# Deferred softmax normalisation in both attention branches, a reordered seven-product output projection, and staged preparation of the FFN input blocks

A Trainium2 kernel in Tile, reviewed for correctness before it was run.

## The reference

~~~python
import math
import jax, jax.numpy as jnp
from jax import lax
import numpy as np
D_MODEL = 1024
BATCH = 1
SEQ = 1024
DEPTH = 1
CHUNK = 64
HEAD_DIM = 64
EPS = 1e-6
ROPE_THETA = 10000.0
A_HEADS = 4
A_LEFT_CHUNKS = 8
A_BAND = (A_LEFT_CHUNKS + 1) * CHUNK
REL_CLIP = 128
B_HEADS = 4
IDX_HEADS = 4
IDX_DIM = 64
TOPK_MAX = 256
Q_BLOCK = 128
C_WIDTH = 512
C_BLOCKS = 8
C_BLOCK_DIM = C_WIDTH // C_BLOCKS
C_CONV = 4
LRU_C = 8.0
N_BRANCH = 3
A_WIDTH = A_HEADS * HEAD_DIM
B_WIDTH = B_HEADS * HEAD_DIM
MIX_WIDTH = A_WIDTH + B_WIDTH + C_WIDTH
D_FF = -(-8 * D_MODEL // (3 * 256)) * 256
IN_SPLITS = (A_WIDTH, A_WIDTH, A_WIDTH,
             B_WIDTH, B_WIDTH, B_WIDTH,
             IDX_HEADS * IDX_DIM, IDX_DIM, IDX_HEADS,
             C_WIDTH, C_WIDTH,
             N_BRANCH * D_MODEL)
D_IN = sum(IN_SPLITS)
kernel_name = "hybrid_chunk_attn_dsa_rglru_gated"
def rms_norm(x, g):
    x32 = x.astype(jnp.float32)
    y = x32 * lax.rsqrt(jnp.mean(x32 * x32, axis=-1, keepdims=True) + EPS)
    return (y * g.astype(jnp.float32)).astype(x.dtype)
def rope_tables(seq):
    pos = jnp.arange(seq, dtype=jnp.float32)
    inv = 1.0 / (ROPE_THETA ** (jnp.arange(0, HEAD_DIM, 2, dtype=jnp.float32) / HEAD_DIM))
    ang = pos[:, None] * inv[None, :]
    ang = jnp.concatenate([ang, ang], axis=-1)
    return jnp.cos(ang), jnp.sin(ang)
def apply_rope(x, cos, sin):
    shape = (cos.shape[0],) + (1,) * (x.ndim - 3) + (cos.shape[1],)
    c, s = cos.reshape(shape), sin.reshape(shape)
    x32 = x.astype(jnp.float32)
    x1, x2 = jnp.split(x32, 2, axis=-1)
    rot = jnp.concatenate([-x2, x1], axis=-1)
    return (x32 * c + rot * s).astype(x.dtype)
def split_cols(z):
    offs, acc = [], 0
    for w in IN_SPLITS[:-1]:
        acc += w
        offs.append(acc)
    return jnp.split(z, offs, axis=-1)
def chunk_relpos_attention(q, k, v, rel_bias, rel_idx):
    b, s, h, d = q.shape
    n_c = s // CHUNK
    qc = q.reshape(b, n_c, CHUNK, h, d)
    pad = ((0, 0), (A_LEFT_CHUNKS, 0), (0, 0), (0, 0), (0, 0))
    kp = jnp.pad(k.reshape(b, n_c, CHUNK, h, d), pad)
    vp = jnp.pad(v.reshape(b, n_c, CHUNK, h, d), pad)
    kb = jnp.concatenate([kp[:, j:j + n_c] for j in range(A_LEFT_CHUNKS + 1)], axis=2)
    vb = jnp.concatenate([vp[:, j:j + n_c] for j in range(A_LEFT_CHUNKS + 1)], axis=2)
    sc = jnp.einsum('bcqhd,bckhd->bhcqk', qc, kb).astype(jnp.float32) * (d ** -0.5)
    bias = rel_bias.astype(jnp.float32)[:, rel_idx]
    sc = sc + bias[:, None]
    key_chunk = jnp.arange(n_c)[:, None] - A_LEFT_CHUNKS + jnp.arange(A_BAND)[None, :] // CHUNK
    valid = key_chunk >= 0
    sc = jnp.where(valid[None, None, :, None, :], sc, -jnp.inf)
    p = jax.nn.softmax(sc, axis=-1).astype(v.dtype)
    o = jnp.einsum('bhcqk,bckhd->bcqhd', p, vb)
    return o.reshape(b, s, h * d)
def indexer_sparse_attention(q, k, v, qi, ki, wi):
    b, s, h, d = q.shape
    topk = min(TOPK_MAX, s // 4)
    n_blk = s // Q_BLOCK
    key_chunk = jnp.arange(s) // CHUNK
    bidx = jnp.arange(b)[:, None, None]
    scale = d ** -0.5
    def to_blocks(t):
        return jnp.moveaxis(t.reshape((b, n_blk, Q_BLOCK) + t.shape[2:]), 1, 0)
    def block(args):
        blk, qb, qib, wib = args
        q_chunk = (blk * Q_BLOCK + jnp.arange(Q_BLOCK)) // CHUNK
        admissible = key_chunk[None, :] <= q_chunk[:, None]
        dots = jnp.einsum('bqhe,bse->bqhs', qib, ki).astype(jnp.float32)
        score = jnp.einsum('bqhs,bqh->bqs', jax.nn.relu(dots), wib.astype(jnp.float32))
        score = jnp.where(admissible[None], score, -jnp.inf)
        _, idx = lax.top_k(score, topk)
        sel_valid = (idx // CHUNK) <= q_chunk[None, :, None]
        ks = k[bidx, idx]
        vs = v[bidx, idx]
        att = jnp.einsum('bqhd,bqkhd->bhqk', qb, ks).astype(jnp.float32) * scale
        att = jnp.where(sel_valid[:, None], att, -jnp.inf)
        p = jax.nn.softmax(att, axis=-1).astype(v.dtype)
        return jnp.einsum('bhqk,bqkhd->bqhd', p, vs)
    out = lax.map(block, (jnp.arange(n_blk), to_blocks(q), to_blocks(qi), to_blocks(wi)))
    return jnp.moveaxis(out, 0, 1).reshape(b, s, h * d)
def rglru_branch(xc, yc, conv_w, conv_b, wa, ba, wx, bx, lam):
    b, s, c = xc.shape
    xp = jnp.pad(xc, ((0, 0), (C_CONV - 1, 0), (0, 0)))
    u = conv_b + sum(xp[:, j:j + s] * conv_w[j] for j in range(C_CONV))
    ub = u.reshape(b, s, C_BLOCKS, C_BLOCK_DIM)
    r = jax.nn.sigmoid(jnp.einsum('bsgi,gij->bsgj', ub, wa).reshape(b, s, c) + ba)
    i = jax.nn.sigmoid(jnp.einsum('bsgi,gij->bsgj', ub, wx).reshape(b, s, c) + bx)
    log_a = -LRU_C * r.astype(jnp.float32) * jax.nn.softplus(-lam.astype(jnp.float32))
    a = jnp.exp(log_a)
    gated_in = jnp.sqrt(-jnp.expm1(2.0 * log_a)) * (i * u).astype(jnp.float32)
    def combine(left, right):
        a1, b1 = left
        a2, b2 = right
        return a1 * a2, a2 * b1 + b2
    _, hs = lax.associative_scan(combine, (a, gated_in), axis=1)
    return hs.astype(xc.dtype) * jax.nn.gelu(yc)
def setup_inputs(seed: int = 0) -> dict:
    key = jax.random.key(seed)
    ks = jax.random.split(key, 20)
    f32 = jnp.float32
    nrm = lambda k, shp: jax.random.normal(k, shp, f32)
    x = nrm(ks[0], (BATCH, SEQ, D_MODEL))
    g_mix = 1.0 + 0.02 * nrm(ks[1], (DEPTH, D_MODEL))
    w_in = nrm(ks[2], (DEPTH, D_MODEL, D_IN)) * D_MODEL ** -0.5
    qk_gain_a = 1.0 + 0.02 * nrm(ks[3], (DEPTH, 2, HEAD_DIM))
    rel_bias = 0.1 * nrm(ks[4], (DEPTH, A_HEADS, 2 * REL_CLIP + 1))
    qk_gain_b = 1.0 + 0.02 * nrm(ks[5], (DEPTH, 2, HEAD_DIM))
    g_idx_k = 1.0 + 0.02 * nrm(ks[6], (DEPTH, IDX_DIM))
    conv_w = nrm(ks[7], (DEPTH, C_CONV, C_WIDTH)) * C_CONV ** -0.5
    conv_b = 0.01 * nrm(ks[8], (DEPTH, C_WIDTH))
    lru_wa = nrm(ks[9], (DEPTH, C_BLOCKS, C_BLOCK_DIM, C_BLOCK_DIM)) * C_BLOCK_DIM ** -0.5
    lru_ba = 0.01 * nrm(ks[10], (DEPTH, C_WIDTH))
    lru_wx = nrm(ks[11], (DEPTH, C_BLOCKS, C_BLOCK_DIM, C_BLOCK_DIM)) * C_BLOCK_DIM ** -0.5
    lru_bx = 0.01 * nrm(ks[12], (DEPTH, C_WIDTH))
    a_c = jax.random.uniform(ks[13], (DEPTH, C_WIDTH), f32, 0.9, 0.999)
    a0 = a_c ** (1.0 / LRU_C)
    lru_lambda = jnp.log(a0) - jnp.log1p(-a0)
    b_gate = 0.01 * nrm(ks[14], (DEPTH, N_BRANCH * D_MODEL))
    row_scale = jnp.concatenate([jnp.full((A_WIDTH,), A_WIDTH ** -0.5, f32),
                                 jnp.full((B_WIDTH,), B_WIDTH ** -0.5, f32),
                                 jnp.full((C_WIDTH,), C_WIDTH ** -0.5, f32)])
    w_branch = nrm(ks[15], (DEPTH, MIX_WIDTH, D_MODEL)) * row_scale[None, :, None]
    w_out = nrm(ks[16], (DEPTH, D_MODEL, D_MODEL)) * D_MODEL ** -0.5
    g_ffn = 1.0 + 0.02 * nrm(ks[17], (DEPTH, D_MODEL))
    w_ffn_in = nrm(ks[18], (DEPTH, D_MODEL, 2 * D_FF)) * D_MODEL ** -0.5
    w_ffn_out = nrm(ks[19], (DEPTH, D_FF, D_MODEL)) * D_FF ** -0.5
    return {"x": x, "g_mix": g_mix, "w_in": w_in, "qk_gain_a": qk_gain_a, "rel_bias": rel_bias,
            "qk_gain_b": qk_gain_b, "g_idx_k": g_idx_k, "conv_w": conv_w, "conv_b": conv_b,
            "lru_wa": lru_wa, "lru_ba": lru_ba, "lru_wx": lru_wx, "lru_bx": lru_bx,
            "lru_lambda": lru_lambda, "b_gate": b_gate, "w_branch": w_branch, "w_out": w_out,
            "g_ffn": g_ffn, "w_ffn_in": w_ffn_in, "w_ffn_out": w_ffn_out}
def reference(x, g_mix, w_in, qk_gain_a, rel_bias, qk_gain_b, g_idx_k, conv_w, conv_b,
              lru_wa, lru_ba, lru_wx, lru_bx, lru_lambda, b_gate, w_branch, w_out,
              g_ffn, w_ffn_in, w_ffn_out):
    b, s, _ = x.shape
    cos, sin = rope_tables(s)
    q_in_band = A_LEFT_CHUNKS * CHUNK + jnp.arange(CHUNK)
    rel_idx = jnp.clip(q_in_band[:, None] - jnp.arange(A_BAND)[None, :], -REL_CLIP, REL_CLIP) + REL_CLIP
    for l in range(DEPTH):
        h = rms_norm(x, g_mix[l])
        z = h @ w_in[l]
        aq, ak, av, bq, bk, bv, iq, ik, iw, cx, cy, gt = split_cols(z)
        hd = lambda t, n: t.reshape(b, s, n, HEAD_DIM)
        y_a = chunk_relpos_attention(rms_norm(hd(aq, A_HEADS), qk_gain_a[l, 0]),
                                     rms_norm(hd(ak, A_HEADS), qk_gain_a[l, 1]),
                                     hd(av, A_HEADS), rel_bias[l], rel_idx)
        q_b = apply_rope(rms_norm(hd(bq, B_HEADS), qk_gain_b[l, 0]), cos, sin)
        k_b = apply_rope(rms_norm(hd(bk, B_HEADS), qk_gain_b[l, 1]), cos, sin)
        q_i = apply_rope(iq.reshape(b, s, IDX_HEADS, IDX_DIM), cos, sin)
        k_i = apply_rope(rms_norm(ik, g_idx_k[l]), cos, sin)
        w_i = iw * (IDX_HEADS ** -0.5 * IDX_DIM ** -0.5)
        y_b = indexer_sparse_attention(q_b, k_b, hd(bv, B_HEADS), q_i, k_i, w_i)
        y_c = rglru_branch(cx, cy, conv_w[l], conv_b[l], lru_wa[l], lru_ba[l],
                           lru_wx[l], lru_bx[l], lru_lambda[l])
        gates = jax.nn.sigmoid(gt + b_gate[l]).reshape(b, s, N_BRANCH, D_MODEL)
        wb = w_branch[l]
        merged = (gates[:, :, 0] * (y_a @ wb[:A_WIDTH])
                  + gates[:, :, 1] * (y_b @ wb[A_WIDTH:A_WIDTH + B_WIDTH])
                  + gates[:, :, 2] * (y_c @ wb[A_WIDTH + B_WIDTH:]))
        x = x + merged @ w_out[l]
        gu = rms_norm(x, g_ffn[l]) @ w_ffn_in[l]
        g_, u_ = jnp.split(gu, 2, axis=-1)
        x = x + (jax.nn.silu(g_) * u_) @ w_ffn_out[l]
    return x
_drawn_inputs = setup_inputs
def setup_inputs(seed=0):
    import zlib
    import numpy as np
    out = dict(_drawn_inputs(seed))
    spreads = {}
    factors = {'g_mix': 4.817,
     'qk_gain_a': 8.0,
     'rel_bias': 8.0,
     'qk_gain_b': 8.0,
     'g_idx_k': 8.0,
     'conv_b': 2.882,
     'lru_ba': 40.019,
     'lru_bx': 39.357,
     'b_gate': 26.327,
     'g_ffn': 11.352}
    for name, (base, spread) in spreads.items():
        noise = np.random.default_rng([zlib.crc32(name.encode()), seed]).standard_normal(out[name].shape)
        drawn = base * np.exp(spread * noise) if base else spread * noise
        out[name] = __import__('jax').numpy.asarray(drawn.astype(out[name].dtype))
    for name, factor in factors.items():
        out[name] = (out[name] * factor).astype(out[name].dtype)
    return out
~~~

## The kernel before

This version passed the check below.

Parts that the change does not touch are left out, as marked.

~~~python
from contextlib import ExitStack
import numpy as np
import concourse.bass as bass
import concourse.tile as tile
from concourse import mybir
from concourse._compat import with_exitstack
from concourse.masks import make_identity
F32 = mybir.dt.float32
F32R = mybir.dt.float32r
I32 = mybir.dt.int32
BF16 = mybir.dt.bfloat16
AF = mybir.ActivationFunctionType
OP = mybir.AluOpType
AX = mybir.AxisListType
PSUM = bass.MemoryType.PSUM
T = 1024
D = 1024
NT = 8
KD = 8
DFF = 2816
NF = DFF // 128
EPS = 1e-6
BIG = 1.0e30
TOPK = 256
BATCH = ((0, 1), (1, 1), (2, 2), (4, 2), (6, 2))
AHEAD = 4
NSLOT = 50
NRING = 7
NPAIR = 6
TILES = ((6, 3, 2, 4), (7, 5, 4))
YL = 3
ORDER = ("KAAGKKKAKKAKAKKKKKKAGGGAKKKKAYAKGGAGAKKKKKKKAKKKAZ"
         "AAAKKGKGZKKKKBCBGBCBCBCBBBZBBFBFBGGBBBBTTWFFWWFFWWW")
COL_AQ, COL_AK, COL_AV = 0, 256, 512
COL_BQ, COL_BK, COL_BV = 768, 1024, 1280
COL_IDX = 1536
COL_CX, COL_CY, COL_GT = 1860, 2372, 2884
SMALL = [("g_mix", 8), ("g_ffn", 8), ("conv_w", 16), ("conv_b", 4), ("bax", 8), ("lam", 4),
# ... lines 39 to 43 left out
NSMALL = _o
class Slots:
# ... lines 46 to 52 left out
    def get(self, shape=(128, 1024), dtype=F32, name="w"):
# ... lines 54 to 56 left out
        t = self.pool.tile(list(shape), dtype, name=f"{name}_{self.n}", tag=f"s{i}", padded_shape=None)
# ... lines 58 to 64 left out
def hybrid_kernel(ctx: ExitStack, tc: tile.TileContext, x, xt, small, cs, bias_a, lru_w, w_idx, w_zg, w_c, w_g, w_b,
                  w_o, w_fi, w_fo, out):
    nc = tc.nc
    V, S, G, PE = nc.vector, nc.scalar, nc.gpsimd, nc.tensor
    const = ctx.enter_context(tc.tile_pool(name="const", bufs=1))
    arena = ctx.enter_context(tc.tile_pool(name="arena", bufs=1))
    dram = ctx.enter_context(tc.tile_pool(name="dram", bufs=1, space=bass.MemoryType.DRAM))
    sl = Slots(arena, range(NRING, NSLOT))
    ring = Slots(arena, range(NRING))
    ident = const.tile([128, 128], F32, name="ident")
    make_identity(nc, ident)
    sm = const.tile([128, NSMALL], F32, name="sm")
    y_dram = [dram.tile([128, T], F32, name=f"yd{n}") for n in range(8)]
    def smc(name, j=0, n=1):
        o, _ = SMALL_OFF[name]
        return sm[:, o + j:o + j + n]
    def split(raw, hi, lo, eng=None):
        S.activation(hi, raw, AF.Copy)
        (eng or V).tensor_tensor(lo, raw, hi.bitcast(F32), op=OP.subtract)
    def load_split(src, shape, name, sl=None, pin=False):
        sl = ring if sl is None else sl
        raw = sl.get(shape, F32, name + "r")
# ... lines 87 to 93 left out
        return hi, lo
    def mm3(o, lh, ll, rh, rl, first, last, **kw):
        PE.matmul(o, lhsT=lh, rhs=rh, start=first, stop=False, **kw)
        PE.matmul(o, lhsT=lh, rhs=rl, start=False, stop=False, **kw)
        PE.matmul(o, lhsT=ll, rhs=rh, start=False, stop=last, **kw)
    mhalf = const.tile([128, 16], F32, name="mhalf")
    V.memset(mhalf, -0.5)
    def rsqrt(dst, src, n, scale):
        v = const.tile([128, n], F32, name="rs_v", tag=f"rsv{n}", bufs=2)
        G.tensor_scalar(v, src, scale, EPS, op0=OP.mult, op1=OP.add)
        G.tensor_tensor(dst, v, mhalf[:, 0:n], op=OP.pow)
    ps = tc.tile_pool(name="ps", bufs=1, space=PSUM)
    psum = ps.__enter__()
    def gbank(shape=(128, 512)):
        return psum.tile(list(shape), F32, name="G", tag="G", bufs=2)
    def sbank(shape=(128, 1024)):
        return psum.tile(list(shape), F32, name="S", tag="S", bufs=2)
    def tbank(shape=(128, 512)):
        return psum.tile(list(shape), F32, name="T", tag="T", bufs=2)
    ss_x = const.tile([128, NT], F32, name="ss_x")
    rs_x = const.tile([128, NT], F32, name="rs_x")
# ... lines 115 to 169 left out
    LO, HI = slice(0, 64), slice(64, 128)
    def stack(p, e, o, scale=None):
        for dst, own, other in ((e, LO, HI), (o, HI, LO)):
            if scale is None:
                S.activation(dst[own], p[own], AF.Copy)
                V.tensor_sub(dst[other], p[own], dst[own].bitcast(F32))
            else:
                S.activation(dst[own], p[own], AF.Copy, scale=scale[own])
                V.scalar_tensor_tensor(dst[other], p[own], scale[own], dst[own].bitcast(F32), op0=OP.mult,
                                       op1=OP.subtract)
    def both(p, kh, kl, scale=None):
        for e, own in enumerate((LO, HI)):
            for half in (LO, HI):
# ... lines 183 to 201 left out
    iw = const.tile([128, NT, 4], F32, name="iw")
    qi = [sl.get((128, T), F32R, "qi") for _ in range(4)]
    kih, kil = sl.get((128, T), F32R, "kih"), sl.get((128, T), F32R, "kil")
    for g in range(2):
# ... lines 206 to 223 left out
        ssk = const.tile([128, 4], F32, name="ssk", bufs=2)
        V.tensor_reduce(ssk, sq, axis=AX.X, op=OP.add)
        rsk = const.tile([128, 4], F32, name="rsk", bufs=2)
# ... lines 227 to 275 left out
    def z_mm(ws, p, t):
        for k in range(KD):
            hh, hl = hT[k]
            wh, wl = ws[k // 4]
            mm3(p, hh[:, 128 * t:128 * t + 128], hl[:, 128 * t:128 * t + 128], wh[:, k % 4], wl[:, k % 4],
                k == 0, k == KD - 1)
    def z_batch(ws, g, name):
        z = sl.get((128, 4, 4, 64), F32, name)
        for a in range(2):
# ... lines 285 to 287 left out
            S.activation(z[:, 2 * a:2 * a + 2].rearrange("p t h d -> p (t h d)"), p.rearrange("p t c -> p (t c)"),
                         AF.Copy)
        return z
    def head_rstd(z):
        sq = sl.get((128, 16, 64), F32, "sq")
        S.activation(sq, z.rearrange("p t h d -> p (t h) d"), AF.Square)
        s16 = const.tile([128, 16], F32, name="s16", bufs=2)
        V.tensor_reduce(s16, sq, axis=AX.X, op=OP.add)
        r16 = const.tile([128, 16], F32, name="r16", bufs=2)
        rsqrt(r16, s16, 16, 1.0 / 64)
        sl.free(sq)
        V.tensor_mul(z.rearrange("p t h d -> p (t h) d"), z.rearrange("p t h d -> p (t h) d"),
                     r16[:, :, None].to_broadcast([128, 16, 64]))
    def to_stack(zs, sq, sk):
        q, kh, kl = ([sl.get((128, T), F32R, n) for _ in range(2)] for n in ("qs", "kh", "kl"))
        for g, z in enumerate(zs):
            c = slice(512 * g, 512 * g + 512)
            for half in range(2):
                pt = tbank((128, 4, 128))
                for j in range(4):
                    PE.transpose(pt[:, j], z[:, j, 2 * half:2 * half + 2].rearrange("p h d -> p (h d)"), ident)
                p = pt.rearrange("p a b -> p (a b)")
                if half == 0:
                    stack(p, q[0][:, c], q[1][:, c], sq)
                else:
                    both(p, [a[:, c] for a in kh], [a[:, c] for a in kl], sk)
            sl.free(z)
        return q, kh, kl
    def done(ws):
        for wh, wl in ws:
            ring.free(wh, wl)
    ga8 = const.tile([128, 1], F32, name="ga8")
    V.tensor_scalar(ga8, smc("ga", 0), 0.125, None, op0=OP.mult)
    def qk_A(gi):
        ws = z_group(gi)
        r = []
        for g in range(2):
            z = z_batch(ws, g, "zA")
            head_rstd(z)
            r.append(z)
        done(ws)
        return r
    def v_group(gi):
        ws = z_group(gi)
        r = [z_batch(ws, g, "v") for g in range(2)]
        done(ws)
        return r
    zA = [qk_A(0)]
    vA = v_group(2)
    def steps_zA():
        zA.append(qk_A(1))
        yield
    def attention(i, b0, pr, qk, v, mask, yT, isB=False):
        nb = i + 1 - b0
        w = nb * 128
        q, kh, kl = qk
        PT = []
        for e in range(2):
            h = 2 * pr + e
            sb = dots(sbank(), q[e][:, 128 * i:128 * i + 128], kh[e], kl[e], 128 * b0, w)
            P = sl.get((128, 1024), F32, "P")
            nm = const.tile([128, 1], F32, name="nm", bufs=4)
            V.tensor_tensor_reduce(P[:, 0:w], sb, mask(h), -1.0, 3.0e38, op0=OP.add,
                                   op1=OP.min, accum_out=nm)
            sm_ = const.tile([128, 1], F32, name="sum", bufs=4)
            S.activation(P[:, 0:w], P[:, 0:w], AF.Exp, bias=nm, scale=-1.0, accum_out=sm_)
            rc = const.tile([128, 1], F32, name="rc", bufs=4)
            V.reciprocal(rc, sm_)
            V.tensor_scalar(P[:, 0:w], P[:, 0:w], rc, None, op0=OP.mult)
            pt_s = sl.get((128, 8, 128), F32, "PT")
            for c0 in range(0, nb, 4):
                c1 = min(c0 + 4, nb)
                pt = tbank((128, 4, 128))
                for b in range(c0, c1):
                    PE.transpose(pt[:, b - c0], P[:, 128 * b:128 * b + 128], ident)
                S.activation(pt_s[:, c0:c1], pt[:, 0:c1 - c0], AF.Copy)
            sl.free(P)
            PT.append(pt_s)
        o = tbank((128, 128))
        for b in range(nb):
            for e in range(2):
                h = 2 * pr + e
                PE.matmul(o[64 * e:64 * e + 64, :], lhsT=v[(b0 + b) // 4][:, (b0 + b) % 4, h, :],
                          rhs=PT[e][:, b, :], start=b == 0, stop=b == nb - 1, skip_group_check=True)
        S.activation(yT[:, 128 * i:128 * i + 128], o, AF.Copy)
        sl.free(*PT)
    def steps_A():
        for pr in range(2):
            bA = []
            for h in (2 * pr, 2 * pr + 1):
                bt = sl.get((128, 640), F32, "biasA")
                nc.gpsimd.dma_start(bt, bias_a[h])
                bA.append(bt)
            yA = sl.get((128, T), F32, "yA")
            qk = to_stack(zA[pr], ga8, smc("ga", 1))
            for i in range(NT):
                b0 = max(0, i - 4)
                w = (i + 1 - b0) * 128
                attention(i, b0, pr, qk, vA, lambda h: bA[h % 2][:, 640 - w:640], yA)
                if i == NT - 1:
                    sl.free(*bA)
                    nc.gpsimd.dma_start(y_dram[pr], yA)
                    sl.free(yA)
                    for a in qk:
                        sl.free(*a)
                    if pr == 1:
                        sl.free(*vA)
                yield
    def softplus_neg(dst, lam, n):
        w = sl.get((128, T), F32, "sp_w")
        z, az, kf, f, e, t, u, ki = (w[:, n * q:n * q + n] for q in range(8))
        ki = ki.bitcast(I32)
        V.tensor_scalar(z, lam, -1.0, None, op0=OP.mult)
        V.tensor_max(az, z, lam)
        V.tensor_scalar(az, az, 87.0, None, op0=OP.min)
        V.tensor_scalar(ki, az, 1.4426950408889634, None, op0=OP.mult)
        V.tensor_copy(kf, ki)
# ... lines 405 to 414 left out
        V.tensor_scalar(t, e, 2.0, None, op0=OP.add)
        V.reciprocal(t, t)
        V.tensor_mul(t, t, e)
        V.tensor_mul(u, t, t)
# ... lines 419 to 426 left out
    sp = const.tile([128, 4], F32, name="sp")
    softplus_neg(sp, smc("lam", 0, 4), 4)
    sp2 = const.tile([128, 4], F32, name="sp2")
    V.tensor_scalar(sp2, sp, 2.0, None, op0=OP.mult)
    spm4 = const.tile([128, 4], F32, name="spm4")
    V.tensor_scalar(spm4, sp, -4.0, None, op0=OP.mult)
    hb = const.tile([128, 32], F32, name="hb")
    V.tensor_scalar(hb[:, 0:8], smc("bax", 0, 8), 0.5, None, op0=OP.mult)
    V.tensor_scalar(hb[:, 8:32], smc("b_gate", 0, 24), 0.5, None, op0=OP.mult)
    def load_split_col(src, name):
        return load_split(src, (128, KD, 128), name)
    def z_col(w, half):
        p = gbank()
        for k in range(KD):
            hh, hl = hT[k]
            mm3(p, w[0][:, k], w[1][:, k], hh[:, 512 * half:512 * half + 512], hl[:, 512 * half:512 * half + 512],
                k == 0, k == KD - 1)
        return p
    def steps_C():
        lw = load_split(lru_w, (128, 8, 128), "lw", sl)
        for c in range(4):
# ... lines 448 to 451 left out
            for hf in range(2):
                p = z_col(wx, hf)
                S.activation(xc[:, 512 * hf:512 * hf + 512], p, AF.Copy)
                S.activation(u[:, 512 * hf:512 * hf + 512], p, AF.Identity, scale=smc("conv_w", 12 + c),
                             bias=smc("conv_b", c))
            ring.free(*wx)
            for j in range(1, 4):
# ... lines 459 to 495 left out
    gq8 = const.tile([128, 64], F32, name="gq8")
# ... lines 497 to 537 left out
    nbig = const.tile([128, 1], F32, name="nbig")
    V.memset(nbig, -BIG)
    junk_v = const.tile([128, T], mybir.dt.uint8, name="junk_v")
    junk_s = const.tile([128, T], mybir.dt.int8, name="junk_s")
    class Chain:
# ... lines 543 to 560 left out
        def col(self, name, dt):
            if name not in self.tiles:
                self.tiles[name] = const.tile([128, len(self.every)], dt, name=name + self.eng)
            return self.tiles[name][:, 0:len(self.tl) if hasattr(self, "tl") else None]
        def count_v(self, ap, op, keep=False, keys=None, junk=None):
            outs = []
            for j, i in enumerate(self.tl):
# ... lines 568 to 606 left out
        def masks(self):
            th = self.th.bitcast(F32)
            gts = self.count_v(th, OP.is_gt, True)
            V.tensor_scalar(self.need, self.cnt, -1.0, float(TOPK), op0=OP.mult, op1=OP.add)
            for j, i in enumerate(self.tl):
                w = (i + 1) * 128
                gt = gts[j]
# ... lines 614 to 619 left out
                V.tensor_add(gt[:, 0:w], gt[:, 0:w], cs_[:, 0:w])
                S.activation(mask[i], gt[:, 0:w], AF.Identity, scale=BIG, bias=nbig)
                sl.free(eq, cs_, gt)
    def steps_topk():
        cv, cs = Chain("V", TILES[0], len(TILES[0])), Chain("S", TILES[1], 6 - len(TILES[0]))
        slots = [sl.get((128, 2 * T), BF16, "key") for _ in range(2)]
        keys, at = {}, [0, 0]
        for i in cv.tl:
            w = (i + 1) * 128
            n = 0 if at[0] + w <= 2 * T else 1
            keys[i] = slots[n][:, at[n]:at[n] + w]
            at[n] += w
            V.tensor_copy(keys[i], score[i].bitcast(BF16)[:, 1::2])
        junk = slots[1][:, at[1]:2 * T]
        for bit in range(31, -1, -1):
            cs.round(bit)
            cv.round(bit, *((keys, junk) if 16 <= bit < 31 else ()))
            if bit == 16:
                sl.free(*slots)
                if cs.n < 3:
                    V.tensor_copy(cs.tiles["th"][:, cs.n:3], cv.th[:, 3:cv.n])
                    cv.take(3)
                    cs.take(3)
            yield
        cs.settle()
        yield
        mp.extend(sl.get((128, 2 * T), BF16, "mask") for _ in range(2))
        mask.update({7: mp[0][:, 0:1024], 6: mp[0][:, 1024:1920], 5: mp[1][:, 0:768], 4: mp[1][:, 768:1408],
                     3: mp[1][:, 1408:1920], 2: m2})
        cv.masks()
        yield
        cs.masks()
        sl.free(*packs)
        yield
    mask, mp = {}, []
    m2 = const.tile([128, 384], BF16, name="m2")
    m01 = const.tile([128, 256], BF16, name="m01")
    V.memset(m01, 0.0)
    V.memset(m01[0:64, 192:256], -BIG)
    def steps_B():
        for pr in range(2):
            yB = sl.get((128, T), F32, "yB")
            qk = to_stack(zB[pr], None, None)
            for i in range(NT):
                w = (i + 1) * 128
                mk = mask[i] if i >= 2 else m01[:, 256 - w:256]
                attention(i, 0, pr, qk, vB, lambda h: mk, yB, True)
                if i == NT - 1:
                    nc.gpsimd.dma_start(y_dram[2 + pr], yB)
                    sl.free(yB)
                    for a in qk:
                        sl.free(*a)
                    if pr == 1:
                        sl.free(*vB, *mp)
                yield
    g_dram = [dram.tile([128, T], F32, name=f"gd{n}") for n in range(24)]
    gates = list(range(24))
    def gate_bias(n):
        return hb[:, 8 + 8 * (n % 3) + n // 3:9 + 8 * (n % 3) + n // 3]
    def steps_G():
        while len(gates) > NPAIR * 2:
            n = gates.pop(0)
            w = load_split_col(w_g[n], "wg")
            gt = ring.get((128, T), F32, "gate")
            for hf in range(2):
                p = z_col(w, hf)
                S.activation(gt[:, 512 * hf:512 * hf + 512], p, AF.Tanh, scale=0.5, bias=gate_bias(n))
            nc.gpsimd.dma_start(g_dram[n], gt)
            ring.free(gt, *w)
            yield
    tq = {}
    def steps_T():
        tmp = Slots(arena, sl.free_list[:4])
        sl.free_list = sl.free_list[4:]
        for kp in range(2):
            if kp:
                yield
            q = {}
            for nm, k0, half in (("12", 0, 1), ("11", 0, 0), ("22", 4, 1), ("21", 4, 0)):
                q[nm] = tmp.get((128, 2, 512), F32, "tq")
                for i in range(2):
                    hi, lo = (a[:, 512 * half:512 * half + 512].bitcast(F32) for a in hT[k0 + 2 * kp + i])
                    V.tensor_tensor(q[nm][:, i], hi, lo, op=OP.add)
            V.tensor_sub(q["11"], q["12"], q["11"])
            V.tensor_tensor(q["12"], q["22"], q["12"], op=OP.subtract)
            V.tensor_sub(q["22"], q["22"], q["11"])
            V.tensor_tensor(q["21"], q["21"], q["22"], op=OP.subtract)
            for name, src in (("T2", "22"), ("T3", "12"), ("T1", "11"), ("T4", "21")):
                tq[name, kp] = (sl.get((128, 2, 512), F32R, "tqh"), sl.get((128, 2, 512), F32R, "tql"))
                split(q[src], *tq[name, kp])
                tmp.free(q[src])
        ring.free_list += sl.free_list + tmp.free_list
        sl.free_list = []
        p1_from[0] = ring
        yield
    nb_ = [0]
    def mbank():
# ... lines 717 to 725 left out
    def g_prod(w, i, name, bank_=None):
        p = (bank_ or mbank)()
        for k in range(4):
            mm3(p, w[0][:, i, k], w[1][:, i, k], *quarter(name, k), k == 0, k == 3)
        return p
    def split_g(raw, n, pool, eng=None):
        if n == 1:
            t = pool.get((128, 2, 4, 128), F32R, "gw")
            split(raw, t[:, 0:1], t[:, 1:2], eng)
            return t[:, 0:1], t[:, 1:2], t
        hi, lo = pool.get((128, n, 4, 128), F32R, "gwh"), pool.get((128, n, 4, 128), F32R, "gwl")
        split(raw, hi, lo, eng)
        return hi, lo, hi, lo
    def load_g(n, pool):
# ... lines 740 to 760 left out
    def steps_W():
        for j in range(NPAIR):
# ... lines 763 to 780 left out
            V.tensor_add(u, x, g_prod(w3, 0, "T3"))
            p5 = g_prod(w12, 0, "T1")
            V.tensor_add(x, x, p5)
            V.tensor_tensor(x, x, y, op=OP.add)
            V.tensor_add(y, u, p5)
            V.tensor_add(u, u, g_prod(w22, 0, "T4"))
            for w in (w4, w12, w3, w22):
                ring.free(*w[2:])
# ... lines 789 to 792 left out
            if j % 2 or j == NPAIR - 1:
                ring.free(pair)
            yield
    gf = gates[24 - 2 * NPAIR:]
    st = {"A": steps_A(), "B": steps_B(), "C": steps_C(), "G": steps_G(), "Z": steps_zB(), "K": steps_topk(),
          "Y": steps_zA(), "T": steps_T(), "F": steps_F(), "W": steps_W()}
    for ch in ORDER:
        next(st[ch])
    for q in st.values():
        assert next(q, None) is None
    rl = ring.free_list
    for hi, lo in hT:
# ... lines 805 to 807 left out
    sl.free_list = hl[YL:]
    for name in ("T2", "T3", "T1", "T4"):
        if name == "T4":
            sl.free_list += rl[11 - YL:]
        for kp in range(2):
            sl.free(*tq[name, kp])
    wb = load_split(w_b[0], (128, KD, 128), "wb", pin=True)
    yT = {}
    def load_gate(n):
        gt = sl.get((128, T), F32, "gl")
# ... lines 818 to 820 left out
    for b, ns in ((2, (4, 5, 6, 7)), (0, (0, 1)), (1, (2, 3))):
        for n in ns:
            yT[n] = load_split(y_dram[n], (128, T), "y", sl, True)
        g0[b] = load_gate(b)
    M = [[None, None] for _ in range(4)]
    def load_wo(q):
        w = [sl.get((128, 2, 512), F32, "wo") for _ in range(2)]
        for kp in range(2):
            tc.keep_in_program_order(nc.sync.dma_start(w[kp], w_o[q, :, 2 * kp:2 * kp + 2]))
        return w
    def comb(dst, a, op, b, eng=V):
        for o, x_, y_ in zip(dst, a, b):
            eng.tensor_tensor(o, x_, y_, op=op)
    def o_split(a, w):
        r = []
        for src, pool in ((a, sl), (w, ring)):
            for kp in range(2):
                hi, lo = pool.get((128, 2, 512), F32R, "oh"), pool.get((128, 2, 512), F32R, "ol")
                split(src[kp], hi, lo)
                r.append((hi, lo))
        return r
    for ot in range(8):
        if ot:
            wb = load_split(w_b[ot], (128, KD, 128), "wb", pin=True)
        if ot % 2 == 0:
            for hf in range(2):
                M[ot // 2][hf] = sl.get((128, 2, 512), F32, "m")
        if ot == 4:
            b11, b12 = load_wo(0), load_wo(1)
            A11 = [M[kp][1] for kp in range(2)]
            nxt = [o_split(A11, b11)]
        if ot == 6:
            ts = [sl.get((128, 2, 512), F32, "t") for _ in range(2)]
            comb(ts, b12, OP.subtract, b11)
            sl.free(*b11)
        for q, (b, ks) in enumerate(((2, (4, 5, 6, 7)), (0, (0, 1)), (1, (2, 3)))):
            gt = load_gate(3 * ot + b) if ot else g0[b]
            mt = sl.get((128, T), F32, "mt") if q else None
            for hf in range(2):
                c = slice(512 * hf, 512 * hf + 512)
                m = M[ot // 2][hf][:, ot % 2]
                p = mbank()
                for k in ks:
                    mm3(p, wb[0][:, k], wb[1][:, k], yT[k][0][:, c], yT[k][1][:, c], k == ks[0], k == ks[-1])
                V.scalar_tensor_tensor(mt[:, c] if q else m, gt[:, c], 1.0, p, op0=OP.add, op1=OP.mult)
                if q:
                    V.tensor_add(m, m, mt[:, c])
# ... lines 868 to 871 left out
    for n in range(8):
        sl.free(*yT[n])
    ring.free_list += [sl.free_list.pop(0) for _ in range(1)]
    x2 = []
    for t in range(NT):
        xt = sl.get((128, D), F32, "x2")
        tc.keep_in_program_order(nc.sync.dma_start(xt, x[128 * t:128 * t + 128, :]))
        x2.append(xt)
    x2_dram = [dram.tile([128, D], F32, name=f"x2d{t}") for t in range(NT)]
    hb_, ny_ = {}, [0]
    ss2 = const.tile([128, NT], F32, name="ss2")
    rs2 = const.tile([128, NT], F32, name="rs2")
    def norm2(g):
        xn = []
        for t in range(4 * g, 4 * g + 4):
            j = sl.get((128, D), F32, "xn")
            S.activation(j, x2[t], AF.Square, accum_out=ss2[:, t:t + 1])
            rsqrt(rs2[:, t:t + 1], ss2[:, t:t + 1], 1, 1.0 / D)
            V.tensor_scalar(j, x2[t], rs2[:, t:t + 1], None, op0=OP.mult)
            nc.gpsimd.dma_start(x2_dram[t], x2[t])
            sl.free(x2[t])
            xn.append(j)
        return xn
    def ybank(shape=(128, 512)):
        ny_[0] += 1
        return bank(shape, 3 + ny_[0] % 5)
    def evac2(xn, kp, at=None):
        raw = sl.get((128, 2, 512), F32, "h2r")
        for k in (2 * kp, 2 * kp + 1):
            p = bank((128, 4, 128), (at + k) % 4) if at is not None else ybank((128, 4, 128))
            for j in range(4):
                PE.transpose(p[:, j], xn[j][:, 128 * k:128 * k + 128], ident)
            S.activation(raw[:, k % 2], p.rearrange("p a b -> p (a b)"), AF.Copy, scale=smc("g_ffn", k))
        return raw
    def keep(name, g, raw):
        hb_[name, g] = (sl.get((128, 2, 512), F32R, "hh"), sl.get((128, 2, 512), F32R, "hl"))
        split(raw, *hb_[name, g])
    def trans2_first(xn):
        raws = [evac2(xn, kp, 0) for kp in range(4)]
        sl.free(*xn)
        for g in range(2):
            keep("11", g, raws[g])
            keep("21", g, raws[2 + g])
        return raws
    def trans2_second(xn, raws):
        pairs = [(evac2(xn, g), evac2(xn, 2 + g)) for g in range(2)]
        sl.free(*xn)
        for g in range(2):
            b11, b21 = raws[g], raws[2 + g]
            b12, b22 = pairs[g]
            t2 = sl.get((128, 2, 512), F32, "t2")
            V.tensor_sub(b11, b12, b11)
            V.tensor_tensor(b12, b22, b12, op=OP.subtract)
            V.tensor_sub(t2, b22, b11)
            V.tensor_tensor(b21, b21, t2, op=OP.subtract)
            for name, r in (("T2", t2), ("T3", b12), ("T1", b11), ("22", b22), ("T4", b21)):
                keep(name, g, r)
                sl.free(r)
    b22, b21 = load_wo(3), load_wo(2)
    A12, A21, A22 = ([M[kp + d][h] for kp in range(2)] for h, d in ((1, 2), (0, 0), (0, 2)))
    ss = [sl.get((128, 2, 512), F32, "s") for _ in range(2)]
    def o_prep(n):
        if n == "5":
            comb(ss, A21, OP.add, A22)
        elif n == "6":
            comb(ts, b22, OP.subtract, ts)
            comb(ss, ss, OP.subtract, A11)
        elif n == "4":
            comb(ts, ts, OP.subtract, b21)
        elif n == "7":
            comb(b12, b22, OP.subtract, b12)
            comb(A21, A11, OP.subtract, A21)
        elif n == "3":
            comb(ss, A12, OP.subtract, ss)
        r = o_split(*{"5": (ss, ts), "6": (ss, ts), "4": (A22, ts), "7": (A21, b12), "2": (A12, b21), "3": (ss, b22)}[n])
        for f in {"4": (A22, ts), "7": (A11, A21, b12), "3": (A12, ss, b21, b22)}.get(n, ()):
            sl.free(*f)
        return r
    adds = {"1": ((1, 0, 1),), "5": ((1, 1, 1), (0, 1, 1)), "6": ((1, 1, 1),), "4": ((0, 0, -1),),
            "7": ((0, 0, 1), (0, 1, 1)), "2": ((1, 0, 1),), "3": ((1, 1, 1),)}
    order = "1564723"
    nxt.append(o_prep("5"))
    ps.__exit__(None, None, None)
    ps = tc.tile_pool(name="ps2", bufs=1, space=PSUM)
    psum = ps.__enter__()
    nb_ = [0]
    def bank(shape=(128, 512), at=0):
        return psum.tile(list(shape), F32, name="B", tag=f"B{at}")
    for s_, n in enumerate(order):
        while len(nxt) < min(2 if s_ < 3 else 3, 7 - s_):
            nxt.append(o_prep(order[s_ + len(nxt)]))
        cur = nxt.pop(0)
        if n == "1":
            X = [bank(at=t) for t in range(4)]
        for t in range(4):
            if n in "167":
                p = X[t]
            else:
                p = bank(at=4 + t)
            c = slice(128 * t, 128 * t + 128)
            for k in range(4):
                (ah, al), (wh, wl) = cur[k // 2], cur[2 + k // 2]
                mm3(p, ah[:, k % 2, c], al[:, k % 2, c], wh[:, k % 2], wl[:, k % 2], k == 0 and n not in "67", k == 3,
                    skip_group_check=True)
            for h, ch, sign in adds[n]:
                xs = x2[4 * h + t][:, 512 * ch:512 * ch + 512]
                V.scalar_tensor_tensor(xs, p, 0.5 * sign, xs, op0=OP.mult, op1=OP.add)
        for i, q in enumerate(cur):
            (ring if i > 1 else sl).free(*q)
        if n == "7":
            xn = norm2(0)
            raws2 = trans2_first(xn)
    xn = norm2(1)
    early, late = ring.free_list[:4], ring.free_list[4:]
    more = [sl.free_list.pop(0) for _ in range(14 - len(early) - len(late))]
    rw = Slots(arena, early[:2] + late[:6])
    rr = Slots(arena, early[2:] + more + late[6:])
    NH = NF // 2
    seq = [NH * f + kk for kk in range(NH) for f in range(2)]
    fw, gx, xb = {}, {}, {}
    pair_dram = [[dram.tile([128, 2, 512], F32, name=f"pd{m}_{kk}") for kk in range(NH)] for m in range(3)]
    s4_dram = [dram.tile([128, 2, 512], F32, name=f"s4d{q}") for q in range((NH + 1) // 2)]
    def split_w(raw, n):
        if n == 1:
            t = rw.get((128, 2, 4, 128), F32R, "fw")
            split(raw, t[:, 0:1], t[:, 1:2])
            return t[:, 0:1], t[:, 1:2], t
        hi, lo = rw.get((128, n, 4, 128), F32R, "fwh"), rw.get((128, n, 4, 128), F32R, "fwl")
        split(raw, hi, lo)
        return hi, lo, hi, lo
    def load_a(j):
        a = rr.get((128, 2, 4, 128), F32, "fa")
        nc.sync.dma_start(a.rearrange("p h k c -> p (h k) c"), w_fi[j, 0])
        fw[j] = (a, split_w(a, 2))
    def prod(w, i, name, p, first=True, last=True):
        for k in range(4):
            hi, lo = hb_[name, k // 2]
            mm3(p, w[0][:, i, k], w[1][:, i, k], hi[:, k % 2], lo[:, k % 2], k == 0 and first, k == 3,
                skip_group_check=True)
        return p
    nx_ = [0]
    def xbank():
        nx_[0] += 1
        return bank(at=nx_[0] % 3)
    def ffn_first(j):
        load_a(j)
        g = gx[j] = sl.get((128, 2, 512), F32, "gx")
        w = fw[j][1]
        xb[j] = prod(w, 0, "11", xbank())
        S.activation(g[:, 0], xb[j], AF.Copy)
        V.tensor_add(g[:, 0], g[:, 0], prod(w, 1, "21", ybank()))
        rw.free(*w[2:])
    def ffn_rest(j):
# ... lines 1025 to 1029 left out
        V.tensor_tensor(s12[:, 0], b[:, 0], b[:, 1], op=OP.add)
        V.tensor_tensor(s12[:, 1], s12[:, 0], a[:, 0], op=OP.subtract)
        V.tensor_tensor(s34[:, 0], a[:, 0], b[:, 0], op=OP.subtract)
        V.tensor_tensor(s34[:, 1], a[:, 1], s12[:, 1], op=OP.subtract)
        w12 = split_w(s12, 2)
        w34 = split_w(s34, 2)
# ... lines 1036 to 1041 left out
        a0, a1 = act[0][:, f], act[1][:, f]
        prod(w12, 1, "T2", x, False)
        S.activation(g[:, 1], x, AF.Copy)
        p5 = prod(w12, 0, "T1", ybank())
        S.activation(a1, p5, AF.Copy)
        gate(g[:, 0])
        prod(w34, 0, "T3", x, False)
        V.tensor_add(a1, a1, x)
        prod(w34, 1, "22", p5, False)
        V.tensor_add(g[:, 1], g[:, 1], p5)
        gate(g[:, 1])
        prod(w22, 0, "T4", x, False)
        V.tensor_mul(a0, g[:, 0], x)
        V.tensor_mul(a1, a1, g[:, 1])
# ... lines 1056 to 1060 left out
        (a11, a12), (a21, a22) = ((act[h][:, 0], act[h][:, 1]) for h in range(2))
        s = sl.get((128, 2, 512), F32, "ss")
        if kk % 2 == 0:
            act["s4"] = sl.get((128, 2, 512), F32, "s4")
        s4 = act["s4"]
        nc.gpsimd.dma_start(pair_dram[0][kk], act[0])
        V.tensor_add(s[:, 0], a21, a22)
        V.tensor_sub(s[:, 1], s[:, 0], a11)
        V.tensor_sub(a21, a11, a21)
        V.tensor_sub(s4[:, kk % 2], a12, s[:, 1])
        nc.gpsimd.dma_start(pair_dram[1][kk], s)
        nc.gpsimd.dma_start(pair_dram[2][kk], act[1])
        sl.free(act[0], act[1], s)
        if kk % 2 or kk == NH - 1:
            n = kk % 2 + 1
            nc.gpsimd.dma_start(s4_dram[kk // 2][:, 0:n], s4[:, 0:n])
            sl.free(s4)
    act = {}
    def gate(t):
        S.activation(t, t, AF.Silu)
    for n in range(2):
        ffn_first(seq[n])
    trans2_second(xn, raws2)
    for n in range(NF):
        ffn_rest(seq[n])
        if n + 2 < NF:
            ffn_first(seq[n + 2])
        if n + 3 == NF:
            fore, sl.free_list = sl.free_list, []
            for nm in ("11", "21"):
                for g in range(2):
                    sl.free(*hb_.pop((nm, g)))
            sl.free_list, fore = fore, sl.free_list
    for pair in hb_.values():
        sl.free(*pair)
    ring = Slots(arena, fore + rw.free_list + rr.free_list + sl.free_list[:9])
    sl.free_list = sl.free_list[9:]
    def load(t, src):
        tc.keep_in_program_order(nc.sync.dma_start(t, src))
        return t
    def split_pair(raw, n=2):
        if n == 1:
            t = ring.get((128, 2, 512), F32R, "fo")
            split(raw, t[:, 0:1], t[:, 1:2])
            return t[:, 0:1], t[:, 1:2], t
        hi, lo = ring.get((128, 2, 512), F32R, "foh"), ring.get((128, 2, 512), F32R, "fol")
        split(raw, hi, lo)
        return hi, lo, hi, lo
    xr, b34 = [], {}
    def load_x(t):
        xr.append(load(sl.get((128, D), F32, "xr"), x2_dram[t]))
    def split_act(m, kk):
        raw = load(ring.get((128, 2, 512), F32, "fa"), pair_dram[m][kk])
        a = split_pair(raw)
        ring.free(raw)
        return a
    def weights(kk, q):
        return load(ring.get((128, 2, 512), F32, "fw"), w_fo[kk, :, q:q + 2])
    def prep1(kk):
        B = weights(kk, 0)
# ... lines 1121 to 1126 left out
    def prep2(kk):
        B = ring.get((128, 512), F32, "fw")
# ... lines 1129 to 1131 left out
        if 0 < kk < 5:
            load_x(kk + 3)
        ts = ring.get((128, 2, 512), F32, "T12")
        V.tensor_sub(ts[:, 0], b34[kk][:, 0], B)
        V.tensor_sub(ts[:, 1], b34[kk][:, 1], ts[:, 0])
        w = split_pair(ts)
        ring.free(ts, B)
        return a, w
    def prep3(kk):
        B = weights(kk, 0)
        a = split_act(2, kk)
        ts = ring.get((128, 2, 512), F32, "T34")
        V.tensor_sub(ts[:, 0], b34[kk][:, 1], b34[kk][:, 0])
        V.tensor_add(ts[:, 1], ts[:, 0], B[:, 1])
        V.tensor_sub(ts[:, 1], ts[:, 1], B[:, 0])
        w = split_pair(ts)
        ring.free(ts, B)
        return a, w
    def prep4(kk):
# ... lines 1151 to 1173 left out
    def quad(h, t, c):
        return xr[4 * h + t][:, 512 * c:512 * c + 512]
    def add_bank(p, h, t, c, sign=1.0):
        o = quad(h, t, c)
        V.scalar_tensor_tensor(o, p, sign, o, op0=OP.mult, op1=OP.add)
# ... lines 1179 to 1212 left out
    LATE = 4
# ... lines 1214 to 1238 left out
_INV = np.array([
# ... lines 1240 to 1290 left out
_ARGS = ["x", "xt", "small", "cs", "bias_a", "lru_w", "w_idx", "w_zg", "w_c", "w_g", "w_b", "w_o", "w_fi", "w_fo"]
def kernel(**inputs):
# ... lines 1293 to 1297 left out
    for name in _ARGS:
        a = np.ascontiguousarray(laid[name])
        arrays["in_" + name] = a
        args.append(nc.dram_tensor("in_" + name, a.shape, mybir.dt.from_np(a.dtype), kind="ExternalInput").ap())
    args.append(nc.dram_tensor("out_y", (T, D), F32, kind="ExternalOutput").ap())
# ... lines 1303 to 1307 left out
~~~

## The change

The attention loops stop normalising each probability tile. They collect the row sums per head pair, then scale the finished transposed output once, using reciprocals that go through a small DRAM buffer and come back broadcast over 64 partitions. The output projection's seven block products are reordered and re-signed so that more sums form in PSUM and each product needs one add into `x2`. Token half 0 then finishes early enough to normalise and transpose while the last two products run. The second half of the FFN operand preparation becomes a generator with an explicit Vector order, interleaved with the first three FFN weight blocks.

~~~diff
--- before.py
+++ after.py
@@ -336,9 +336,9 @@
     vA = v_group(2)
     def steps_zA():
         zA.append(qk_A(1))
         yield
-    def attention(i, b0, pr, qk, v, mask, yT, isB=False):
+    def attention(i, b0, pr, qk, v, mask, yT, sums):
         nb = i + 1 - b0
         w = nb * 128
         q, kh, kl = qk
         PT = []
@@ -348,13 +348,9 @@
             P = sl.get((128, 1024), F32, "P")
             nm = const.tile([128, 1], F32, name="nm", bufs=4)
             V.tensor_tensor_reduce(P[:, 0:w], sb, mask(h), -1.0, 3.0e38, op0=OP.add,
                                    op1=OP.min, accum_out=nm)
-            sm_ = const.tile([128, 1], F32, name="sum", bufs=4)
-            S.activation(P[:, 0:w], P[:, 0:w], AF.Exp, bias=nm, scale=-1.0, accum_out=sm_)
-            rc = const.tile([128, 1], F32, name="rc", bufs=4)
-            V.reciprocal(rc, sm_)
-            V.tensor_scalar(P[:, 0:w], P[:, 0:w], rc, None, op0=OP.mult)
+            S.activation(P[:, 0:w], P[:, 0:w], AF.Exp, bias=nm, scale=-1.0, accum_out=sums[:, e, i:i + 1])
             pt_s = sl.get((128, 8, 128), F32, "PT")
             for c0 in range(0, nb, 4):
                 c1 = min(c0 + 4, nb)
                 pt = tbank((128, 4, 128))
@@ -370,23 +366,36 @@
                 PE.matmul(o[64 * e:64 * e + 64, :], lhsT=v[(b0 + b) // 4][:, (b0 + b) % 4, h, :],
                           rhs=PT[e][:, b, :], start=b == 0, stop=b == nb - 1, skip_group_check=True)
         S.activation(yT[:, 128 * i:128 * i + 128], o, AF.Copy)
         sl.free(*PT)
+    def pair_sums():
+        return const.tile([128, 2, NT], F32, name="sums", bufs=2)
+    rc_dram = [dram.tile([2, NT, 128], F32, name=f"rcd{n}") for n in range(4)]
+    def normalise(n, yT, sums):
+        rc = const.tile([128, 2, NT], F32, name="rc", bufs=2)
+        V.reciprocal(rc, sums)
+        nc.gpsimd.dma_start(rc_dram[n].rearrange("e i p -> p e i"), rc)
+        nT = sl.get((128, T), F32, "nT")
+        for e, half in enumerate((LO, HI)):
+            nc.gpsimd.dma_start(nT[half], rc_dram[n][e:e + 1].rearrange("e i p -> e (i p)").to_broadcast([64, T]))
+        V.tensor_mul(yT, yT, nT)
+        sl.free(nT)
     def steps_A():
         for pr in range(2):
             bA = []
             for h in (2 * pr, 2 * pr + 1):
                 bt = sl.get((128, 640), F32, "biasA")
                 nc.gpsimd.dma_start(bt, bias_a[h])
                 bA.append(bt)
-            yA = sl.get((128, T), F32, "yA")
+            yA, sums = sl.get((128, T), F32, "yA"), pair_sums()
             qk = to_stack(zA[pr], ga8, smc("ga", 1))
             for i in range(NT):
                 b0 = max(0, i - 4)
                 w = (i + 1 - b0) * 128
-                attention(i, b0, pr, qk, vA, lambda h: bA[h % 2][:, 640 - w:640], yA)
+                attention(i, b0, pr, qk, vA, lambda h: bA[h % 2][:, 640 - w:640], yA, sums)
                 if i == NT - 1:
                     sl.free(*bA)
+                    normalise(pr, yA, sums)
                     nc.gpsimd.dma_start(y_dram[pr], yA)
                     sl.free(yA)
                     for a in qk:
                         sl.free(*a)
@@ -657,15 +666,16 @@
     V.memset(m01, 0.0)
     V.memset(m01[0:64, 192:256], -BIG)
     def steps_B():
         for pr in range(2):
-            yB = sl.get((128, T), F32, "yB")
+            yB, sums = sl.get((128, T), F32, "yB"), pair_sums()
             qk = to_stack(zB[pr], None, None)
             for i in range(NT):
                 w = (i + 1) * 128
                 mk = mask[i] if i >= 2 else m01[:, 256 - w:256]
-                attention(i, 0, pr, qk, vB, lambda h: mk, yB, True)
+                attention(i, 0, pr, qk, vB, lambda h: mk, yB, sums)
                 if i == NT - 1:
+                    normalise(2 + pr, yB, sums)
                     nc.gpsimd.dma_start(y_dram[2 + pr], yB)
                     sl.free(yB)
                     for a in qk:
                         sl.free(*a)
@@ -846,9 +856,9 @@
             for hf in range(2):
                 M[ot // 2][hf] = sl.get((128, 2, 512), F32, "m")
         if ot == 4:
             b11, b12 = load_wo(0), load_wo(1)
-            A11 = [M[kp][1] for kp in range(2)]
+            A11 = [M[kp][0] for kp in range(2)]
             nxt = [o_split(A11, b11)]
         if ot == 6:
             ts = [sl.get((128, 2, 512), F32, "t") for _ in range(2)]
             comb(ts, b12, OP.subtract, b11)
@@ -886,9 +896,9 @@
         for t in range(4 * g, 4 * g + 4):
             j = sl.get((128, D), F32, "xn")
             S.activation(j, x2[t], AF.Square, accum_out=ss2[:, t:t + 1])
             rsqrt(rs2[:, t:t + 1], ss2[:, t:t + 1], 1, 1.0 / D)
-            V.tensor_scalar(j, x2[t], rs2[:, t:t + 1], None, op0=OP.mult)
+            S.activation(j, x2[t], AF.Copy, scale=rs2[:, t:t + 1])
             nc.gpsimd.dma_start(x2_dram[t], x2[t])
             sl.free(x2[t])
             xn.append(j)
         return xn
@@ -897,16 +907,17 @@
         return bank(shape, 3 + ny_[0] % 5)
     def evac2(xn, kp, at=None):
         raw = sl.get((128, 2, 512), F32, "h2r")
         for k in (2 * kp, 2 * kp + 1):
-            p = bank((128, 4, 128), (at + k) % 4) if at is not None else ybank((128, 4, 128))
+            p = ybank((128, 4, 128)) if at is None else bank((128, 4, 128), 4 + (at + k) % 4)
             for j in range(4):
                 PE.transpose(p[:, j], xn[j][:, 128 * k:128 * k + 128], ident)
             S.activation(raw[:, k % 2], p.rearrange("p a b -> p (a b)"), AF.Copy, scale=smc("g_ffn", k))
         return raw
     def keep(name, g, raw):
         hb_[name, g] = (sl.get((128, 2, 512), F32R, "hh"), sl.get((128, 2, 512), F32R, "hl"))
-        split(raw, *hb_[name, g])
+        S.activation(hb_[name, g][0], raw, AF.Copy)
+        return V.tensor_sub(hb_[name, g][1], raw, hb_[name, g][0].bitcast(F32))
     def trans2_first(xn):
         raws = [evac2(xn, kp, 0) for kp in range(4)]
         sl.free(*xn)
         for g in range(2):
@@ -915,42 +926,62 @@
         return raws
     def trans2_second(xn, raws):
         pairs = [(evac2(xn, g), evac2(xn, 2 + g)) for g in range(2)]
         sl.free(*xn)
+        yield
+        last = []
+        def step(f, *a):
+            if not last:
+                last.append(f(*a))
+                return
+            with tc.issue_after(last[0].ins):
+                last[0] = f(*a)
+        t2 = [sl.get((128, 2, 512), F32, "t2") for _ in range(2)]
         for g in range(2):
-            b11, b21 = raws[g], raws[2 + g]
+            step(V.tensor_sub, raws[g], pairs[g][0], raws[g])
+            step(V.tensor_sub, t2[g], pairs[g][1], raws[g])
+        for g in range(2):
+            step(keep, "T2", g, t2[g])
+        yield
+        for g in range(2):
+            step(keep, "T1", g, raws[g])
+            sl.free(raws[g])
+        for g in range(2):
             b12, b22 = pairs[g]
-            t2 = sl.get((128, 2, 512), F32, "t2")
-            V.tensor_sub(b11, b12, b11)
-            V.tensor_tensor(b12, b22, b12, op=OP.subtract)
-            V.tensor_sub(t2, b22, b11)
-            V.tensor_tensor(b21, b21, t2, op=OP.subtract)
-            for name, r in (("T2", t2), ("T3", b12), ("T1", b11), ("22", b22), ("T4", b21)):
-                keep(name, g, r)
-                sl.free(r)
+            step(V.tensor_sub, b12, b22, b12)
+            step(keep, "T3", g, b12)
+            sl.free(b12)
+        for g in range(2):
+            step(keep, "22", g, pairs[g][1])
+            sl.free(pairs[g][1])
+        for g in range(2):
+            step(V.tensor_sub, raws[2 + g], raws[2 + g], t2[g])
+            step(keep, "T4", g, raws[2 + g])
+            sl.free(raws[2 + g], t2[g])
+        yield
     b22, b21 = load_wo(3), load_wo(2)
-    A12, A21, A22 = ([M[kp + d][h] for kp in range(2)] for h, d in ((1, 2), (0, 0), (0, 2)))
-    ss = [sl.get((128, 2, 512), F32, "s") for _ in range(2)]
+    A12, A21, A22 = ([M[kp + d][h] for kp in range(2)] for h, d in ((0, 2), (1, 0), (1, 2)))
+    ss, s4_ = ([sl.get((128, 2, 512), F32, "s") for _ in range(2)] for _ in range(2))
     def o_prep(n):
         if n == "5":
             comb(ss, A21, OP.add, A22)
+        elif n == "3":
+            comb(ss, ss, OP.subtract, A11)
+            comb(s4_, A12, OP.subtract, ss)
         elif n == "6":
             comb(ts, b22, OP.subtract, ts)
-            comb(ss, ss, OP.subtract, A11)
-        elif n == "4":
-            comb(ts, ts, OP.subtract, b21)
         elif n == "7":
             comb(b12, b22, OP.subtract, b12)
             comb(A21, A11, OP.subtract, A21)
-        elif n == "3":
-            comb(ss, A12, OP.subtract, ss)
-        r = o_split(*{"5": (ss, ts), "6": (ss, ts), "4": (A22, ts), "7": (A21, b12), "2": (A12, b21), "3": (ss, b22)}[n])
-        for f in {"4": (A22, ts), "7": (A11, A21, b12), "3": (A12, ss, b21, b22)}.get(n, ()):
+        elif n == "4":
+            comb(ts, b21, OP.subtract, ts)
+        r = o_split(*{"5": (ss, ts), "3": (s4_, b22), "6": (ss, ts), "2": (A12, b21), "7": (A21, b12),
+                      "4": (A22, ts)}[n])
+        for f in {"3": (s4_,), "6": (ss,), "2": (A12,), "7": (A11, A21, b12, b22), "4": (A22, ts, b21)}.get(n, ()):
             sl.free(*f)
         return r
-    adds = {"1": ((1, 0, 1),), "5": ((1, 1, 1), (0, 1, 1)), "6": ((1, 1, 1),), "4": ((0, 0, -1),),
-            "7": ((0, 0, 1), (0, 1, 1)), "2": ((1, 0, 1),), "3": ((1, 1, 1),)}
-    order = "1564723"
+    adds = {"1": (0, 0), "5": (1, 1), "3": (0, 1), "6": (0, 1), "2": (0, 0), "7": (1, 1), "4": (1, 0)}
+    order = "1536274"
     nxt.append(o_prep("5"))
     ps.__exit__(None, None, None)
     ps = tc.tile_pool(name="ps2", bufs=1, space=PSUM)
     psum = ps.__enter__()
@@ -963,23 +994,22 @@
         cur = nxt.pop(0)
         if n == "1":
             X = [bank(at=t) for t in range(4)]
         for t in range(4):
-            if n in "167":
-                p = X[t]
-            else:
-                p = bank(at=4 + t)
+            if n == "5" and t == 0:
+                Y = [bank(at=4 + u) for u in range(4)]
+            p = X[t] if n in "1674" else Y[t] if n in "53" else bank(at=4 + t)
             c = slice(128 * t, 128 * t + 128)
             for k in range(4):
                 (ah, al), (wh, wl) = cur[k // 2], cur[2 + k // 2]
-                mm3(p, ah[:, k % 2, c], al[:, k % 2, c], wh[:, k % 2], wl[:, k % 2], k == 0 and n not in "67", k == 3,
+                mm3(p, ah[:, k % 2, c], al[:, k % 2, c], wh[:, k % 2], wl[:, k % 2], k == 0 and n in "152", k == 3,
                     skip_group_check=True)
-            for h, ch, sign in adds[n]:
-                xs = x2[4 * h + t][:, 512 * ch:512 * ch + 512]
-                V.scalar_tensor_tensor(xs, p, 0.5 * sign, xs, op0=OP.mult, op1=OP.add)
+            h, ch = adds[n]
+            xs = x2[4 * h + t][:, 512 * ch:512 * ch + 512]
+            V.scalar_tensor_tensor(xs, p, 0.5, xs, op0=OP.mult, op1=OP.add)
         for i, q in enumerate(cur):
             (ring if i > 1 else sl).free(*q)
-        if n == "7":
+        if n == "2":
             xn = norm2(0)
             raws2 = trans2_first(xn)
     xn = norm2(1)
     early, late = ring.free_list[:4], ring.free_list[4:]
@@ -1077,14 +1107,13 @@
             sl.free(s4)
     act = {}
     def gate(t):
         S.activation(t, t, AF.Silu)
-    for n in range(2):
+    for n, _ in enumerate(trans2_second(xn, raws2)):
         ffn_first(seq[n])
-    trans2_second(xn, raws2)
     for n in range(NF):
         ffn_rest(seq[n])
-        if n + 2 < NF:
+        if 0 < n and n + 2 < NF:
             ffn_first(seq[n + 2])
         if n + 3 == NF:
             fore, sl.free_list = sl.free_list, []
             for nm in ("11", "21"):
~~~

## The check

The check is the build for the chip, then a run in the instruction-level simulator with its race detector on. The run must end, and the outputs must be finite and agree with the reference within bounds. The ways it can end:

A. it passes
B. a data race: two accesses to the same memory (SBUF, PSUM or DRAM) that nothing orders, a PSUM bank conflict among them
C. a semaphore race: a wait that different increments can meet, or an increment or clear that is not ordered with a wait and can change what the wait sees
D. deadlock or hang: instructions wait on each other for ever, whether the build finds the cycle, the simulator stops, or the run times out
E. NaN or inf turns up in an output or on the way
F. wrong values: finite, but they differ from the reference by more than the check allows
G. a read of memory that was never written or still holds another tile's data, or an access out of bounds
H. the build refuses the kernel: no space, an operand or instruction that the hardware rules do not allow, or a check of the builder such as low-precision accumulation
I. the chip stops the program with an error

## The review, before the run

**Deferred normalisation.** `accum_out=sums[:, e, i:i + 1]` fills all 16 columns over `i` = 0..7 and `e` = 0, 1 before `V.reciprocal(rc, sums)`. The partition is the query row.
- Layout: `rc_dram[n]` is `[e, i, p]`, read back as `e (i p)`. Column 128i+p of `nT[half]` therefore gets the reciprocal for query 128i+p of head `e`. `yT` has head `e` in partitions 64e..64e+63, so this matches.
- Ordering: `rc_dram`, `nT` and `yT` are tracked tiles, so write, broadcast read, multiply and store are ordered. Each `rc_dram[n]` is used once.
- Numerics: exponentials are at most 1 and each sum is at least 1, so nothing overflows.
- Slots: attention holds three slots at its peak (`PT`, `P`, `PT`) and returns them before `nT` takes one.
- `sums` has two buffers for four pairs. `ORDER` runs all 16 A steps before the first B step.

**Least trusted line.** `nc.gpsimd.dma_start(rc_dram[n].rearrange("e i p -> p e i"), rc)` writes DRAM with a last-dimension step of 128 elements. The DMA page of the Trainium skill says such a transfer becomes one descriptor per element. That is 2048 four-byte runs, about 128 per engine, which is slow but small. `e` and `i` merge into one dimension of 16, so the pattern stays simple. What remains is a builder that refuses non-contiguous transfers.

**Output projection algebra.** With row 1 as token half 0:
- S1 = A21+A22 and S2 = S1−A11 (`ss`); S4 = A12−S2 (`s4_`); S3 = A11−A21.
- T1 = b12−b11 and T2 = b22−T1 (`ts`); T3 = b22−b12; the last is b21−T2, the negated T4.
- Order 1,5,3,6,2,7,4 gives C11 = M1+M2, C22 = M5+(M1+M6+M7), C12 = (M5+M3)+(M1+M6) and C21 = M1+M6+M7−M4. All four are right.
- Preparation follows the same order, and every free follows the last emitted read.

**PSUM.** Start is set for `n in "152"`. Products 6, 7 and 4 accumulate on `X`, and 3 accumulates on `Y`. X keeps B0–B3 until product 4. The early transposes moved to `4 + (at + k) % 4`, so they miss the live X banks. Y's last read comes at product 3, before product 2 reuses B4–B7.

**Early norm.** After product 2 both columns of half 0 are complete. Products 7 and 4 touch only `x2[4 + t]`, so freeing `x2[0..3]` is safe.

**Slot counts.** Some list code is hidden. The visible sizes imply 12 ring slots and 10 free `sl` slots before `ss` is taken.
- The new order dips 8 below that, leaving 2 free; the old one dipped 6.
- Ring use peaks at 3×4 = 12.
- After the loop `sl` has 22, and `more` leaves 20. `trans2_second` then bottoms out at 4 and ends at 6 with two `gx` tiles held.

**FFN staging.** The generator yields three times, so `ffn_first` runs for `seq[0..2]`. The guard `0 < n` skips the duplicate, and every index is issued once.
- Three `xbank` tiles use B1, B2 and B0, exactly the three available.
- `rr` holds three `a` tiles plus what appear to be `b`, `s12` and `s34`: exactly 6 of 6. This is tight, and part of `ffn_rest` is not shown.
- The block formulas match the old ones. `raws[g]` is freed only after T1 is kept, and `t2` only after T4.
- `issue_after` edges run forward in program order on Vector.

**Other.** `S.activation(j, x2[t], AF.Copy, scale=...)` uses a per-partition scale as `evac2` already does.

The refusal risk is the strided DMA write or the exactly full `rr` list.

A 70%, B 3%, C 1%, D 4%, E 1%, F 5%, G 2%, H 13%, I 1%

Forecast: A

## The result

The version passed the check. It also gave the right result on a Trainium2 chip.

## Which parts matter

Each of these was run through the same check:

- the change without its part at lines 340 to 356 (from `def attention(i, b0, pr, qk, v, mask, yT, isB=False):`) of the kernel before: was refused by the build ("AssertionError: In a pool, same tags must have the same bufs, align_bytes and offset, but bufs 2 != 4 or align_bytes 32 != 32 or offset None != None for rc /   line 1337, in kernel: hybrid_kernel(tc, *args) /   line 814, in hybrid_kernel: next(st[ch])")

## Why

The check passed and the chip agreed. The one left-out run bears only on the attention edit; the rest is read from the code.

**Deferred sums.** `accum_out=sums[:, e, i:i + 1]` gives each head and query block its own column. The subtracted term is the row maximum, since `nm` is the minimum of the negated scores. Each sum is therefore at least 1 and the reciprocal is safe. `V.reciprocal(rc, sums)` is emitted under `if i == NT - 1:`, after all 16 columns of the pair are written, and Tile orders that read behind the Scalar writes. Calling `normalise` one trip earlier would have read two unwritten columns (not run).

**Turning a column into a row.** The sums lie with the query on the partition, while `yT` has the query on the free axis. The write `rc_dram[n].rearrange("e i p -> p e i")` and the read `"e i p -> e (i p)"` agree: column 128i+p of `nT[half]` holds head `e`, query 128i+p. Attention puts head `e` in `o[64 * e:64 * e + 64, :]`, which is the same half. The two sides have to agree on the order of `i` and `p`; a mismatch that the builder accepted would give wrong finite values (not run). Each pair has its own `rc_dram[n]`.

**The attention edit must go with `normalise`.** With only the lines from `def attention` put back, the build stopped with "bufs 2 != 4" for `rc`. The old loop makes `rc` with `bufs=4` and the new helper makes it with `bufs=2`, in the same `const` pool and under the same default tag. That run shows a name clash. It does not test the numerics of the deferral.

**Seven products.** With token half 0 as row 1, the preparations give S1, S2, S4, S3 and T1, T2, T3, with the last weight factor as `comb(ts, b21, OP.subtract, ts)`, that is b21 − T2. The X banks hold M1, then M1+M6, then +M7, then the last product, which already carries its sign. The Y banks hold M5, then M5+M3. Through `adds` this gives C11 = M1+M2, C12 = M5+M3+M1+M6, C22 = M5+M1+M6+M7 and C21 = M1+M6+M7 plus the last product. Keeping the old `comb(ts, ts, OP.subtract, b21)` with the new always-positive 0.5 would have flipped one term (not run).

**Start flags and banks.** `k == 0 and n in "152"` starts only the products that open a bank; 6, 7, 4 and 3 add to a partial sum that Vector has read in between. The page "PSUM — Partial Sum Buffer" of the Trainium skill allows a synchronised read in mid-group. X keeps B0–B3 until product 4. The early transposes therefore moved to `4 + (at + k) % 4`. The old index would have asked for banks that X still holds.

**Early half.** After product 2, `x2[0..3]` has had all its adds: 1 and 2 on column half 0, 3 and 6 on column half 1. Products 7 and 4 touch only `x2[4 + t]`. Triggering `norm2(0)` one product sooner would have missed M2 (not run).

**FFN staging.** The generator yields three times, so `ffn_first` covers `seq[0..2]`. The guard `0 < n` leaves n = 1..19 for `seq[3..21]`, which makes 22 in all, equal to `NF`. Dropping the guard would have issued `seq[2]` twice. Three `xbank` tiles use the three banks that `nx_[0] % 3` names. The edges from `issue_after` run forward on Vector.

**Not settled.** No run isolates the product order, the bank move, the norm on Scalar or the generator. The slot counts depend partly on lines left out; the finished build shows that they suffice, not by how much.

## On a chip

A simulator pass alone leaves open whether the accumulator columns and mid-group PSUM reads are ordered tightly enough on silicon; the page "VectorE: DVE Perf Modes" of the Trainium skill reports stale reads there of a Scalar accumulator output used as the next scale when no semaphore intervenes; here the reader of `sums` is Vector, behind a wait that Tile emits. Here the kernel also gave the right result on a Trainium2 chip, which covers that run's timing and inputs. Nothing shown measures speed.

## The review in hindsight

The forecast was right. The deciding steps were the algebra check ("All four are right"), the start-flag and bank argument ("X keeps B0–B3 until product 4") and the layout match for `rc_dram`. Each rested on printed lines and is consistent with the result.

The place named as least trusted, the strided write into `rc_dram`, was accepted by the build and ran. Its cost estimate was never at issue in this check.

There is one real gap. The review checked how many buffers `sums` has but never asked whether a new tile name meets an old one in the `const` pool. `rc` existed before with `bufs=4` and returns with `bufs=2`. It is safe only because the change also deletes the old `rc` line in `attention`. The left-out run failed on exactly this, and comparing the removed and added `const.tile` lines would have shown it.

The slot arithmetic was offered as resting partly on hidden code, which was fair.

## What to carry to other kernels

When a change moves a computation and reuses a tile name, look through the whole pool for that tag: Tile refuses one tag with two `bufs` values, so in the same edit the old allocation has to go, the two have to match, or one of them needs another tag. When a block-product scheme is reordered, write out every output block from the preparations, start flags and adds, and check that an early consumer comes after the last add into its rows. When an accumulation bank lives longer than before, check every other user of that bank index inside the longer span.
